# A change to a kernel

A Trainium2 kernel in raw Bass. Each change is traced through the code before it is run; then its result is given, and at the end why.

## The inputs

From the reference program:

~~~python
D_MODEL = 1024
BATCH = 1
SEQ = 2048
DEPTH = 1
DEC_BATCH = 1
DEC_SEQ = 32
PAST_LEN = 1024
CHUNK = 64
MIX_WIDTH = D_MODEL
SB_WIDTH = MIX_WIDTH // 2
SB_HEAD_DIM = 64
SB_HEADS = SB_WIDTH // SB_HEAD_DIM
POOL_WIDTH = MIX_WIDTH - SB_WIDTH
POOL_WINDOWS = (2, 4, 8, 16)
POOL_GROUPS = len(POOL_WINDOWS)
POOL_GC = POOL_WIDTH // POOL_GROUPS
POOL_HIST = max(POOL_WINDOWS) - 1
IN_WIDTH = 3 * SB_WIDTH + POOL_WIDTH
D_FF = -(-8 * D_MODEL // (3 * 256)) * 256
Q_BLOCK = 128
ALPHA = (2 * DEPTH) ** 0.25
BETA = (8 * DEPTH) ** -0.25
LN_EPS = 1e-5
kernel_name = "stickbreak_pool_hybrid_stream_step"
_drawn_inputs = setup_inputs
def setup_inputs(seed: int = 0) -> dict:
    key = jax.random.key(seed)
    ks = jax.random.split(key, 16)
    f32 = jnp.float32
    nrm = lambda k_, s: jax.random.normal(k_, s, f32)
    col_scale = jnp.concatenate([jnp.ones((2 * SB_WIDTH,), f32), jnp.full((SB_WIDTH,), BETA, f32),
                                 jnp.ones((POOL_WIDTH,), f32)])
    return {
        "x_prompt": nrm(ks[0], (BATCH, SEQ, D_MODEL)),
        "x_sample": nrm(ks[1], (DEC_BATCH, DEC_SEQ, D_MODEL)),
        "cache_k": nrm(ks[2], (DEC_BATCH, PAST_LEN, SB_HEADS, SB_HEAD_DIM)),
        "cache_v": nrm(ks[3], (DEC_BATCH, PAST_LEN, SB_HEADS, SB_HEAD_DIM)) * BETA,
        "state_pool": nrm(ks[4], (DEC_BATCH, POOL_HIST, POOL_WIDTH)),
        "w_in": nrm(ks[5], (D_MODEL, IN_WIDTH)) * (D_MODEL ** -0.5) * col_scale[None, :],
        "pool_w": nrm(ks[6], (POOL_GROUPS, POOL_GC, POOL_GC)) * (POOL_GC ** -0.5),
        "pool_scale": 1.0 + 0.02 * nrm(ks[7], (POOL_WIDTH,)),
        "w_out": nrm(ks[8], (MIX_WIDTH, D_MODEL)) * (MIX_WIDTH ** -0.5) * BETA,
        "ln1_g": 1.0 + 0.02 * nrm(ks[9], (D_MODEL,)),
        "ln1_b": 0.02 * nrm(ks[10], (D_MODEL,)),
        "w_gate": nrm(ks[11], (D_MODEL, D_FF)) * (D_MODEL ** -0.5),
        "w_up": nrm(ks[12], (D_MODEL, D_FF)) * (D_MODEL ** -0.5) * BETA,
        "w_down": nrm(ks[13], (D_FF, D_MODEL)) * (D_FF ** -0.5) * BETA,
        "ln2_g": 1.0 + 0.02 * nrm(ks[14], (D_MODEL,)),
        "ln2_b": 0.02 * nrm(ks[15], (D_MODEL,)),
    }
def setup_inputs(seed=0):
    import zlib
    import numpy as np
    out = dict(_drawn_inputs(seed))
    spreads = {}
    factors = {'cache_k': 20.968,
     'pool_scale': 22.05,
     'ln1_g': 2.813,
     'ln1_b': 2.873,
     'ln2_g': 8.238,
     'ln2_b': 8.231,
     'cache_v': 4.312}
    for name, (base, spread) in spreads.items():
        noise = np.random.default_rng([zlib.crc32(name.encode()), seed]).standard_normal(out[name].shape)
        drawn = base * np.exp(spread * noise) if base else spread * noise
        out[name] = __import__('jax').numpy.asarray(drawn.astype(out[name].dtype))
    for name, factor in factors.items():
        out[name] = (out[name] * factor).astype(out[name].dtype)
    return out
~~~

## The kernel

This version passes the check below. Parts that the changes do not touch are left out, as marked.

~~~python
import itertools
from collections import namedtuple
from contextlib import ExitStack, contextmanager
import concourse.bass as bass
from concourse import mybir
F32 = mybir.dt.float32
F32R = mybir.dt.float32r
ALU = mybir.AluOpType
ACT = mybir.ActivationFunctionType
P = 128
D = 1024
KD = D // P
SEQ = 2048
DEC = 32
# ... lines 15 to 29 left out
BLOCKS = 4
BT = 4
BW = BT * P
# ... lines 33 to 49 left out
ITEMS = list_items()
N = len(ITEMS)
BASE = [next(n for n in range(N) if ITEMS[n].block == b) for b in range(BLOCKS)] + [N]
def r32(ap):
    return ap.bitcast(F32)
def build(nc, x_prompt, x_sample, xT_prompt, xT_sample, cache_kT, cache_v, state_poolT, w_in, pool_w, pool_scaleT,
# ... lines 56 to 71 left out
    def sem(n):
        used.append(nc.alloc_semaphore(name=n))
        return used[-1]
    @contextmanager
    def phase():
        with ExitStack() as ctx:
# ... lines 78 to 81 left out
            with nc.Block() as block:
                @block.sync
                def _(sp):
# ... lines 85 to 89 left out
    def sb(ctx, n, shape, dt=F32):
        return ctx.enter_context(nc.sbuf_tensor(n, shape, dt))
    with top:
        passed = nc.alloc_semaphore(name="passed")
        bank = [top.enter_context(nc.psum_tensor(f"bank{i}", [P, 512], F32)) for i in range(8)]
# ... lines 95 to 100 left out
        with phase() as ctx:
            stream(nc, ctx, sem, sb, passed, bank, ident, ident_r, mask, mask_r, maskd_r, eps_t, qT_d, kT_d, kcT_d,
                   vp_d, vs_d, vc_d, mixT_d, xp, xs, xT_prompt, xT_sample, cache_kT, cv, state_poolT, w_in, pool_w,
                   pool_scaleT, w_out, ln1_g, ln1_b, w_gate, w_up, w_down, ln2_g, ln2_b, yp, ys, kp_out, vp_out, ks_out, vs_out, pp_out, ps_out)
def stream(nc, ctx, sem, sb, passed, bank, ident, ident_r, mask, mask_r, maskd_r, eps_t, qT_d, kT_d, kcT_d, vp_d, vs_d, vc_d,
           mixT_d, xp, xs, xT, xT_s, ckT, cv, state, w_in, pool_w, pool_scale, w_out, ln1_g, ln1_b, w_gate, w_up, w_down,
           ln2_g, ln2_b, yp, ys, kp_out, vp_out, ks_out, vs_out, pp_out, ps_out):
    XW = BW + DEC
    SAMPLE_ROWS, SAMPLE_COLS = slice(P - 2 * DEC, P - DEC), slice(XW + DEC - P, XW + DEC)
    LOW_ROWS, LOW_COLS = slice(P - DEC, P), slice(XW, XW + DEC)
# ... lines 111 to 114 left out
    PAIRS = FC // 2
# ... lines 116 to 121 left out
    stats, mv = sb(ctx, "stats", [P, BT + 1, 2, 6]), sb(ctx, "mv", [P, BT + 1, 2])
# ... lines 123 to 125 left out
        lo = sb(ctx, n, [P, *dims], F32R)
# ... lines 127 to 134 left out
    dw = [[sb(ctx, f"dw_hi{u}", [P, D], F32R), *twice(f"dw_lo{u}", (D,))] for u in range(2)]
    hT = [[sb(ctx, f"hT_hi{u}", [P, XW + DEC], F32R), *twice(f"hT_lo{u}", (XW,))] for u in range(2)]
    sb(ctx, "room", [P, ROOM // 4])
    room_end = nc.sbuf_base
    at = [0]
    def piece(n, dims, dt=F32R, rows=P):
        size = 4
        for x in dims:
            size *= x
        size = -(-size // 32) * 32
        at[0] += size
        assert at[0] <= ROOM
        return nc.alloc_sbuf_tensor_at(n, [rows, *dims], dt, offset=room_end - ROOM + at[0] - size)
    def again(n, dims, dt, rows=P):
        size = 4
        for d in dims:
            size *= d
        return nc.alloc_sbuf_tensor_at(n, [rows, *dims], dt, offset=room_end - ROOM + at[0] - size)
    k_st = [piece(f"k_st{u}", (BW,)) for u in range(RK)]
    v_st = [piece(f"v_st{u}", (BT, P)) for u in range(RV)]
    q_st = [piece(f"q_st{u}", (2, BW)) for u in range(2)]
    beta = [piece(f"beta{u}", (BW,), F32) for u in range(RB)]
    left = [piece(f"left{u}", (BW + 8,), F32) for u in range(RL)]
    aT = [[piece(f"aT{u}{j}", (BW,)) for j in range(2)] for u in range(2)]
    o_hi, o_lo = piece("o_hi", (BW,)), piece("o_lo", (BW,))
    o_t = again("o_t", (BW,), F32)
    o_top = nc.alloc_sbuf_tensor_at("o_top", [P, BW], F32, offset=room_end - ROOM + at[0] - 8 * BW)
    def rows_for(g):
        return slice(0, HD) if g % 2 == 0 else slice(HD, P)
    at[0] = 0
    mixT = [piece(f"mixT{j}", (KD, w)) for j, w in enumerate((XW + DEC, BW))]
    wo = []
    for u in range(2):
# ... lines 168 to 173 stand in the diff
        def tile(self, n, dims, dt=F32R, rows=P):
            size = 4
            for x in dims:
                size *= x
            t = nc.alloc_sbuf_tensor_at(n, [rows, *dims], dt, offset=self.at)
            self.at += -(-size // 32) * 32
            assert self.at <= self.end, n
            return t
# ... lines 182 to 186 left out
    slot3_room, acc_s_room = Places(gw3_from, 8 * KD * P), Places(acc_s_from, 4 * D)
    def staging(b, main, d_room, col_room):
        w, wide = (XW, S0 + DEC) if b == 0 else (BW, SEEN + BW)
        n = "first" if b == 0 else "later"
# ... lines 191 to 287 left out
    u_link, d_made, d_hi_done, d_lo_done = (sem(f"u_{n}") for n in ("link", "d", "d_hi", "d_lo"))
# ... lines 289 to 305 left out
    wo_hi, wo_lo, m_sums, m_added = (sem(n) for n in ("wo_hi", "wo_lo", "m_sums", "m_added"))
    bn, var, lnd, rs, centred, normed, shifted = (
        sem(f"n_{n}") for n in ("bn", "var", "ln", "rs", "centred", "normed", "shifted"))
    x_turned, x_hi, x_lo = (sem(f"x_{n}") for n in ("turned", "hi", "lo"))
    g_loaded = [sem(f"g_loaded{u}") for u in range(4)]
    d_loaded = [sem(f"d_loaded{u}") for u in range(2)]
    g_hi, g_lo, u_lo, d_hi, d_lo = (sem(n) for n in ("g_hi", "g_lo", "u_lo", "d_hi", "d_lo"))
    gate_up, sig, silu, prod, h_hi, h_lo, down, summed = (
        sem(f"f_{n}") for n in ("gate_up", "sig", "silu", "prod", "h_hi", "h_lo", "down", "sum"))
    y_stored, filled = sem("y_stored"), sem("filled")
    last_up, last_prod, last_hi, last_lo = (sem(f"last_{n}") for n in ("up", "prod", "hi", "lo"))
    folded = sem("folded")
    blank, made, cast = sem("c_blank"), sem("c_made"), sem("c_cast")
    gain_moved, end_normed, end_shifted = sem("end_gain"), sem("end_normed"), sem("end_shifted")
    GU_BANK, D_BANK, Z_BANK, T_BANK, O_BANK = 0, 2, 4, 6, 7
# ... lines 321 to 343 left out
    for n, it in enumerate(ITEMS):
        if n == it.macro:
# ... lines 346 to 348 left out
            if it.first:
                last = max(m for m in range(N) if ITEMS[m].group == it.group)
# ... lines 351 to 372 left out
        return next(g for g, (lo, hi) in enumerate(SEGMENTS) if lo <= n < hi)
    def tiles_of(b):
        return BT + (b == BLOCKS - 1)
    def tile(b, t):
        return acc_s[:, :] if t == BT else acc[b % 2][:, t, :]
    def rows_of(t):
        return SAMPLE_ROWS if t == BT else slice(0, P)
    def cols_of(t):
        return SAMPLE_COLS if t == BT else slice(t * P, t * P + P)
    LEAD, PIECES = 13, 10
    MIX_SUM, MIX_ADD = LEAD + 3, LEAD + 4
    def mix_count(b):
        return 4 * sum(tiles_of(a) for a in range(b))
# ... lines 386 to 390 left out
    LN = [(1, 0), (1, 1), (2, 0), (1, 2), (2, 1), (1, 3), (2, 2), (2, 3)]
    ln_tiles = [sum(tiles_of(b) for _, b in LN[:i]) for i in range(len(LN) + 1)]
# ... lines 393 to 403 left out
        total, before = sum(weights), 0
# ... lines 405 to 418 left out
    def gu_bank(g, n):
        return bank[(GU_BANK if n == 0 else Z_BANK) + g]
    d_before = [2 * PAIRS * sum(tiles_of(a) for a in range(b)) for b in range(BLOCKS + 1)]
    def downs_done(b, p):
        return d_before[b] + 2 * tiles_of(b) * (p + 1)
# ... lines 424 to 428 left out
    with nc.Block() as block:
        @block.sync
        def _(sp):
# ... lines 432 to 451 left out
            def load_v(j):
# ... lines 453 to 460 left out
                if it.sample and it.first:
                    sp.dma_start(r32(slot[0:DEC, 0, :]), r32(vs_d[ld.head])).then_inc(v_loaded[ld.slot], 16)
# ... lines 463 to 529 left out
            def load_parameters(which, b):
                i = ln_index(which, b)
                if i:
                    sp.wait_ge(shifted, ln_tiles[i])
                for dst, src in zip((gain, bias), (ln1_g, ln1_b) if which == 1 else (ln2_g, ln2_b)):
                    sp.dma_start(dst[:], src.rearrange("(a n) -> a n", a=1).broadcast_to([P, D])).then_inc(par_loaded, 16)
# ... lines 536 to 555 left out
            def load_wo(b, c):
                if c >= 2:
                    sp.wait_ge(m_sums, mix_count(b) + (c - 1) * tiles_of(b))
                sp.dma_start(wo[c % 2][2][:], w_out[c])\
                  .then_inc(wo_loaded[c % 2], 16)
            def mixing(b, m):
# ... lines 562 to 579 left out
                if m == MIX_SUM + 4 * nt and b < BLOCKS - 1:
                    sp.wait_ge(m_sums, mix_count(b + 1))
                    begin_segment(b + 1)
            def background(slot):
                for kind, b, s in due.get(slot, ()):
                    (attention, mixing)[kind](b, s)
            def load_gate(L):
# ... lines 587 to 589 left out
                    sp.wait_ge(gate_up, L - 3)
                elif L < 3:
                    sp.wait_ge(p_done, NP - 2 + L)
                else:
                    for kind in (KEY, VALUE):
                        sp.wait_ge(col_stored[kind], col_stored_before(4 * BLOCKS))
# ... lines 596 to 602 stand in the diff
                else:
# ... lines 604 to 610 stand in the diff
                sp.dma_start(dst, tile(b, t)[rows_of(t), :]).then_inc(y_stored, 16)
            def load_w(n):
                kind, c = place(n)[1:]
                if n >= 3:
                    sp.wait_ge(p_done, n - 2)
                sp.dma_start(gw[(n + 2) % 3][2][:], w_in[W_COLUMN[kind] + c])\
# ... lines 617 to 626 left out
            def store_pair(n, dst, row):
                b, u = n // 16, pair_of(n)
                for j in range(2):
                    sp.dma_start(r32(dst[j, row:row + P, b * BW:(b + 1) * BW]), r32(qk[b][u][j][:, 0:BW]))\
                      .then_inc(parts_stored[u], 16)
                    if b == 0:
                        sp.dma_start(r32(dst[j, row:row + P, SEQ:TOK]), r32(qk[b][u][j][:, BW:XW]))\
# ... lines 634 to 641 left out
            def store_columns(n):
# ... lines 643 to 646 left out
                if b == 0:
                    sp.dma_start(dst_s[c * P:(c + 1) * P, :], col[b][kind][:, BW:XW]).then_inc(col_stored[kind], 16)
# ... lines 649 to 663 left out
            def load_cached_keys(t):
                if t:
                    sp.wait_ge(vc_lo, t)
                c, half = divmod(t, 2)
                sp.dma_start(kin[:], ckT[c * P:(c + 1) * P, half * SBW:(half + 1) * SBW]).then_inc(kc_loaded, 16)
            def store_cached_keys(t):
                sp.wait_ge(kc_lo, t + 1)
                c, half = divmod(t, 2)
# ... lines 672 to 764 left out
            for half in range(2):
                cols = slice(half * 512, half * 512 + 512)
                sp.wait_ge(end_shifted, half + 1)
# ... lines 768 to 772 left out
        def _(pe):
            def scores(n, heads):
# ... lines 775 to 778 left out
                if 0 in heads:
# ... lines 780 to 783 left out
                    if it.block >= 1 and n - BASE[it.block] < 4:
                        pe.wait_ge(m_added, mix_count(it.block))
                for h in heads:
# ... lines 787 to 790 left out
                    for j in range(2):
                        last = h == len(keys) - 1 and j == 1
# ... lines 793 to 865 left out
            def mixing(b, m):
# ... lines 867 to 875 left out
                if mix_count(b) + j >= 2:
                    pe.wait_ge(m_added, mix_count(b) + j - 1)
                products = ((0, 0), (0, 1), (1, 0))[0:2 if t == BT else 3]
# ... lines 879 to 882 left out
                x.then_inc(m_sums, 1)
            def background(slot):
                for kind, g, s in due.get(slot - FIRST_HEADS, ()):
                    if kind == ATTENTION:
                        first_heads(g, s)
                for kind, g, s in due.get(slot - 1, ()):
                    if kind == ATTENTION:
                        turning(g, s)
                for kind, b, s in due.get(slot, ()):
                    (attention, mixing)[kind](b, s)
            def turn_x(b, t):
                pe.wait_ge(shifted, ln_tiles[ln_index(1, b)] + t + 1)
                if b:
                    pe.wait_ge(prod, 2 * PAIRS * b)
                else:
                    pe.wait_ge(p_vlo, 4 * BLOCKS)
                    pe.wait_ge(pooled_lo, 4 * BLOCKS)
                pe.wait_ge(x_lo, XP + BT * b + t)
                for k in range(KD):
                    m = pe.transpose(bank[(GU_BANK if b else D_BANK) + k // 4][:, (k % 4) * P:(k % 4 + 1) * P],
                                     tile(b, t)[:, k * P:(k + 1) * P], ident[:, :])
                m.then_inc(x_turned, 1)
            def product(b, s):
# ... lines 906 to 908 left out
                first, w = parts[part]
# ... lines 910 to 915 left out
                hi, lo, _ = gw[(n + 2) % 3]
# ... lines 917 to 948 left out
            def gate(b, p, e, g, i):
                pair = PAIRS * b + p
                L = 4 * pair + 2 * e + g
                if i == 0:
# ... lines 953 to 957 left out
                    if p == 0 and e == 0 and g == 0:
                        pe.wait_ge(x_lo, XP + BT * b + tiles_of(b))
                parts = chunks(b)
                work = [(n, k) for n in range(len(parts)) for k in range(KD)]
                for n, k in work[2 * len(parts) * i:2 * len(parts) * (i + 1)]:
                    first, w = parts[n]
                    for s, (a, x) in enumerate(((0, 0), (0, 1), (1, 0))):
                        m = pe.matmul(gu_bank(g, n)[:, 0:w], gw[L % 4][a][:, k, :], x1T[x][:, k, first:first + w],
# ... lines 966 to 970 left out
            def first_gate_and_up(i):
                half, g = divmod(i // 2, 2)
                if i == 2:
                    turn_x(0, BT - 1)
                if i % 2 == 0 and half == 0:
                    pe.wait_ge((g_lo, u_lo)[g], 1)
                    pe.wait_ge(p_evicted[g], NP // 2)
                if i % 2 == 0:
                    pe.wait_ge(x_lo, XP + 2 * half + 2)
                cols = slice(half * (BW // 2), (half + 1) * (BW // 2))
                for k in range(i % 2 * (KD // 2), (i % 2 + 1) * (KD // 2)):
                    for s, (a, x) in enumerate(((0, 0), (0, 1), (1, 0))):
                        m = pe.matmul(gu_bank(g, 0)[:, cols], gw[g][a][:, k, :], x1T[x][:, k, cols],
# ... lines 984 to 1013 stand in the diff
                    S = PS * b + s
                    if S == 8:
                        pe.wait_ge(made, 2)
                        pe.wait_ge(cast, 8)
                    if b == BLOCKS - 1 and s in (PS - 4, PS - 2):
                        turn_x(0, (s - PS + 4) // 2)
# ... lines 1020 to 1024 left out
                    background(next(slot))
            turn_x(0, 2)
            for b in range(BLOCKS):
                for p in range(PAIRS):
                    if b + p == 0:
                        for i in range(8):
                            first_gate_and_up(i)
                            background(next(slot))
                    else:
                        for i in range(4):
                            gate(b, p, 0, 0, i)
# ... lines 1036 to 1054 stand in the diff
            def attention(g, s):
                lo, hi = SEGMENTS[g]
                u = lo + s - AT_V - 1
                if lo <= u < hi and closes_group(u):
                    og = ITEMS[u].group
                    act.wait_ge(av_done, u + 1)
# ... lines 1061 to 1063 left out
                    to, src = o_t[rows, :], bank[O_BANK][HD:P, :]
                    if ITEMS[u].sample:
                        to, src = o_t[rows, 0:P].rearrange("d (h t) -> d h t", h=4), own_heads(bank[O_BANK][HD:P, 0:DEC])
                    act.activation(to, src, ACT.Copy).then_inc(o_low, 1)
                u = lo + s - AT_HI
                if lo <= u < hi:
# ... lines 1070 to 1073 left out
                    act.activation(aT[u % 2][0][:, cols], bank[t_at[u]][:, cols], ACT.Copy).then_inc(aT_hi, 1)
                n = lo + s - AT_BETA
                if lo <= n < hi:
                    it = ITEMS[n]
                    z = bank[z_at[n]][:, 0:it.width]
# ... lines 1079 to 1082 left out
                    act.activation(beta[n % RB][:, 0:it.width], z, ACT.Sigmoid).then_inc(beta_done, 1)
                    act.activation(z, z, ACT.Sigmoid, scale=-1.0).then_inc(rest_done, 1)
                u = lo + s - AT_V - 2
                if lo <= u < hi and closes_group(u):
                    og, w = ITEMS[u].group, P if ITEMS[u].sample else BW
                    act.wait_ge(o_sum, og + 1)
                    act.activation(o_hi[rows_for(og), 0:w], o_t[rows_for(og), 0:w], ACT.Copy).then_inc(o_hi_done, 1)
            def deviation(i, tiles, op):
                act.wait_ge(var, ln_tiles[i] + tiles.stop)
                act.preload_act_table_set("natural_log_exp_and_others")
                reciprocal_root(i, tiles, op)
            def reciprocal_root(i, tiles, op):
                act.wait_ge(var, ln_tiles[i] + tiles.stop)
                act.wait_ge(normed, ln_tiles[i] + (tiles.start if i == len(LN) - 1 else 0))
# ... lines 1097 to 1100 left out
            def norm(i, t, op):
                x = tile(LN[i][1], t)
                act.wait_ge(rs, op + 1)
                act.wait_ge(centred, ln_tiles[i] + t + 1)
                act.activation(x, x, ACT.Copy, scale=rstd[:, t:t + 1]).then_inc(normed, 1)
            def mixing(b, m):
                nt = tiles_of(b)
                for c in range(4):
                    if m == (LEAD, LEAD + 1, MIX_SUM + 2 * nt - 1, MIX_SUM + 3 * nt - 1)[c]:
                        act.wait_ge(wo_loaded[c % 2], 16 * (2 * b + c // 2 + 1))
                        hi, _, raw = wo[c % 2]
                        act.activation(hi[:], raw[:], ACT.Copy).then_inc(wo_hi, 1)
                i = ln_index(1, b)
                if m == norm_step(b) - 1:
                    deviation(i, slice(0, nt), i)
# ... lines 1116 to 1120 left out
            def background(slot):
                for kind, b, s in due.get(slot, ()):
                    (attention, mixing)[kind](b, s)
            def second_norm(b, p, group, i):
                if b and (p, group, i) == (1, 0, 3):
                    deviation(ln_index(2, b - 1), slice(0, BT), ln_index(2, b - 1))
                if b and (p, group, i) in NORM_AT:
                    norm(ln_index(2, b - 1), NORM_AT.index((p, group, i)), ln_index(2, b - 1))
            def gate_hi(L):
                act.wait_ge(g_loaded[L % 4], 16 * (L // 4 + 1))
# ... lines 1131 to 1141 stand in the diff
                else:
                    for u in range(2):
# ... lines 1144 to 1156 stand in the diff
                for q in range(2):
                    src = bank[at + q][:, :].rearrange("p (k n) -> p k n", k=4)
                    m = act.activation(x1T[0][:, 4 * q:4 * q + 4, cols], src[:, :, rows_of(t)], ACT.Copy)
                m.then_inc(x_hi, 1)
            def weights_hi(n):
                act.wait_ge(w_loaded[(n + 2) % 3], 16 * (n // 3 + 1))
                hi, _, raw = gw[(n + 2) % 3]
                act.activation(hi[:], raw[:], ACT.Copy).then_inc(w_hi, 1)
            def pieces_hi(b, x):
# ... lines 1166 to 1171 left out
                act.activation(x1T[0][x_part(b, x)], x_raw(b, x), ACT.Copy).then_inc(x_hi, 1)
            def whole(n):
# ... lines 1174 to 1179 left out
                for src, cols in evictions(b, n):
                    m = act.activation(col[b][kind][:, cols], src, ACT.Copy)
# ... lines 1182 to 1244 left out
            def cached_keys_hi(t):
# ... lines 1246 to 1248 left out
                act.activation(kparts[:, 0, :], kin[:], ACT.Copy).then_inc(kc_hi, 1)
# ... lines 1250 to 1286 left out
            for b in range(BLOCKS):
                for p in range(PAIRS):
# ... lines 1289 to 1318 left out
                    for i in range(4):
                        background(next(slot))
# ... lines 1321 to 1327 left out
                if b < BLOCKS - 1:
                    for d in range(2 * BT):
                        background(next(slot))
# ... lines 1331 to 1334 left out
                        if d == 2 * BT - 2 and tiles_of(b + 1) > BT:
                            turned_hi(XP + BT * (b + 1) + BT, GU_BANK, BT)
                else:
                    for n, (first, w) in enumerate(chunks(b)):
                        if n == 0:
                            act.wait_ge(last_prod, 1)
# ... lines 1341 to 1347 stand in the diff
            for half in range(2):
                act.activation(bank[Z_BANK + half][:], gain[:, half * 512:half * 512 + 512], ACT.Copy).then_inc(gain_moved, 1)
            act.preload_act_table_set("natural_log_exp_and_others")
            for t in range(BT):
                reciprocal_root(last, slice(t, t + 1), last + t)
                norm(last, t, last + t)
            reciprocal_root(last, slice(BT, BT + 1), last + BT)
            act.wait_ge(rs, last + BT + 1)
            for half in range(2):
                x = acc_s[:, half * 512:half * 512 + 512]
                act.wait_ge(centred, ln_tiles[last] + BT + 1)
                act.activation(x, x, ACT.Copy, scale=rstd[:, BT:BT + 1]).then_inc(end_normed, 1)
        @block.vector
        def _(dve):
            def attention(g, s):
                lo, hi = SEGMENTS[g]
                u = lo + s - AT_V - 1
                if lo <= u < hi and closes_group(u):
# ... lines 1366 to 1370 left out
                    to, src = o_top[rows, :], bank[O_BANK][0:HD, :]
                    if ITEMS[u].sample:
                        to, src = o_top[rows, 0:P].rearrange("d (h t) -> d h t", h=4), own_heads(bank[O_BANK][0:HD, 0:DEC])
# ... lines 1374 to 1378 left out
                if lo <= u < hi:
                    cols = columns(u)
                    dve.wait_ge(aT_hi, u + 1)
                    dve.tensor_tensor(aT[u % 2][1][:, cols], bank[t_at[u]][:, cols], r32(aT[u % 2][0][:, cols]),
                                      ALU.subtract).then_inc(aT_lo, 1)
                n = lo + s - AT_LEFT
                if lo <= n < hi:
# ... lines 1386 to 1390 left out
                    dve.tensor_tensor_scan(out[:, 0:w][:, ::-1], bank[z_at[n]][:, 0:w][:, ::-1],
                                           zero_t[:, 0:1].broadcast_to([P, w]), out[:, w:w + 1],
                                           ALU.mult, ALU.max).then_inc(left_done, 1)
                u = lo + s - AT_V - 2
                if lo <= u < hi and closes_group(u):
                    og, w = ITEMS[u].group, P if ITEMS[u].sample else BW
                    dve.wait_ge(o_hi_done, og + 1)
# ... lines 1398 to 1409 stand in the diff
                x = tile(LN[i][1], t)
                if t == 0:
                    dve.wait_ge(par_loaded, 32 * (i + 1))
                dve.wait_ge(var, ln_tiles[i] + t + 1)
                dve.scalar_tensor_tensor(x, x, mv[:, t, 0:1], gain[:], ALU.subtract, ALU.mult).then_inc(centred, 1)
            def fold(done):
                dve.tensor_copy(low[SAMPLE_ROWS, :], acc_s[LOW_ROWS, :]).then_inc(folded, 1)
                dve.wait_ge(folded, done + 1)
            def add_fold(done):
                dve.tensor_tensor(acc_s[SAMPLE_ROWS, :], acc_s[SAMPLE_ROWS, :], low[SAMPLE_ROWS, :], ALU.add).then_inc(folded, 1)
                dve.wait_ge(folded, done + 2)
            def mixing(b, m):
                nt = tiles_of(b)
                for c in range(4):
                    if m == (LEAD + 1, LEAD + 2, MIX_SUM + 2 * nt - 1, MIX_SUM + 3 * nt - 1)[c]:
                        dve.wait_ge(wo_hi, 4 * b + c + 1)
                        hi, lo, raw = wo[c % 2]
                        dve.tensor_tensor(lo[:], raw[:], r32(hi[:]), ALU.subtract).then_inc(wo_lo, 1)
                j = m - MIX_ADD
                if 0 <= j < 4 * nt:
                    c, t = divmod(j, nt)
                    if j == 0:
                        dve.wait_ge(x_loaded, 16 * (BT * (b + 1) + (nt > BT)))
                    dve.wait_ge(m_sums, mix_count(b) + j + 1)
# ... lines 1434 to 1438 left out
                if 0 <= t < BT:
                    dve.wait_ge(m_added, mix_count(b) + 3 * nt + t + 1)
                    statistics(i, t)
                if 0 <= t - 1 < BT:
                    centre(i, t - 1)
                if nt > BT:
                    if t == BT:
                        dve.wait_ge(m_added, mix_count(b) + 4 * nt)
                        fold(0)
                    if t == BT + 1:
                        add_fold(0)
                        dve.memset(acc_s[LOW_ROWS, :], 0.0).then_inc(folded, 1)
                    if t == BT + 2:
                        dve.wait_ge(folded, 3)
                        statistics(i, BT)
                    if t == BT + 3:
                        centre(i, BT)
            def background(slot):
                for kind, b, s in due.get(slot, ()):
                    (attention, mixing)[kind](b, s)
            def gate_lo(L):
                dve.wait_ge(g_hi, L + 1)
                dve.tensor_tensor(gw[L % 4][1][:], gw[L % 4][2][:], r32(gw[L % 4][0][:]), ALU.subtract)\
                   .then_inc(g_lo, 1)
            def times_gate(b, p, e):
# ... lines 1464 to 1470 stand in the diff
                pair = PAIRS * b + p
# ... lines 1472 to 1489 stand in the diff
                index = downs_done(b, p - 1) + d
                dve.wait_ge(down, index + 1)
                x = tile(b, t)[:, half * 512:half * 512 + 512]
                if p == 0:
                    m = dve.scalar_tensor_tensor(x, x, ALPHA, bank[D_BANK + index % 2][:], ALU.mult, ALU.add)
                else:
                    dve.wait_ge(summed, index - 2 * tiles_of(b) + 1)
                    m = dve.tensor_tensor(x, bank[D_BANK + index % 2][:], x, ALU.add)
                m.then_inc(summed, 1)
            def second_norm(b, p, group, i):
                if b and (p, group, i) in STATS_AT:
                    t = STATS_AT.index((p, group, i))
                    dve.wait_ge(summed, d_before[b] - 2 * BT + 2 * t + 2)
                    statistics(ln_index(2, b - 1), t)
                if b and (p, group, i) in CENTRE_AT:
                    centre(ln_index(2, b - 1), CENTRE_AT.index((p, group, i)))
            def weights_lo(n):
                dve.wait_ge(w_hi, n + 1)
                hi, lo, raw = gw[(n + 2) % 3]
                dve.tensor_tensor(lo[:], raw[:], r32(hi[:]), ALU.subtract).then_inc(first_w_lo, 1)
# ... lines 1510 to 1530 left out
            def link(m):
                m.then_inc(u_link, 1)
                dve.wait_ge(u_link, next(links))
# ... lines 1534 to 1564 left out
            def cached_keys_lo(t):
                dve.wait_ge(kc_hi, t + 1)
                dve.tensor_tensor(kparts[:, 1, :], kin[:], r32(kparts[:, 0, :]), ALU.subtract).then_inc(kc_lo, 1)
            def pieces_lo(b, x):
                dve.wait_ge(x_hi, x_before(b) + x + 1)
                to = x_part(b, x)
                dve.tensor_tensor(x1T[1][to], x_raw(b, x), r32(x1T[0][to]), ALU.subtract).then_inc(x_lo, 1)
# ... lines 1572 to 1590 left out
            for b in range(BLOCKS):
                for s in range(PS):
# ... lines 1593 to 1598 left out
                    if S == 4:
# ... lines 1600 to 1603 left out
                        for h in range(4):
                            span = slice(DEC * h, DEC * h + DEC)
                            dve.tensor_copy(maskd_r[span, 0:DEC], mask[span, span]).then_inc(cast, 1)
# ... lines 1607 to 1627 left out
                    if (b, s - 1) in KC_AT:
                        cached_keys_lo(KC_AT.index((b, s - 1)))
# ... lines 1630 to 1634 left out
            turned_lo(XP + 2, D_BANK, 2)
            dve.wait_ge(pooled, 4 * BLOCKS)
            dve.memset(acc_s[:], 0.0).then_inc(filled, 1)
            for b in range(BLOCKS):
                for p in range(PAIRS):
                    pair = PAIRS * b + p
                    more = pair + 1 < PAIRS * BLOCKS
                    for i in range(4):
                        if pair == 0 and i == 2:
                            turned_lo(XP + 3, D_BANK, 3)
                        background(next(slot))
                        if i == 0 and p:
                            times_up(b, p - 1, 1)
                        if i == 2 and p:
                            hidden_lo(b, p - 1, 1)
                        if i == 3:
                            gate_lo(4 * pair + 2)
# ... lines 1652 to 1658 stand in the diff
                        second_norm(b, p, 1, i)
# ... lines 1660 to 1666 stand in the diff
                        background(next(slot))
                        if i == 0:
                            times_up(b, p, 0)
                        if i == 1 and more:
                            gate_lo(4 * pair + 4)
                        if i == 2:
                            hidden_lo(b, p, 0)
                        second_norm(b, p, 2, i)
                    for i in range(4):
                        background(next(slot))
# ... lines 1677 to 1679 left out
                if b < BLOCKS - 1:
                    for d in range(2 * BT):
                        background(next(slot))
# ... lines 1683 to 1687 left out
                        add_down(b, PAIRS - 1, d)
                        if d == 2 * BT - 2 and tiles_of(b + 1) > BT:
                            turned_lo(XP + BT * (b + 1) + BT, GU_BANK, BT)
                else:
                    dve.wait_ge(silu, 2 * PAIRS * BLOCKS)
                    for n, (first, w) in enumerate(chunks(b)):
                        cols = slice(first, first + w)
                        if n == 0:
# ... lines 1696 to 1716 stand in the diff
                    x = tile(b, t)[:, half * 512:half * 512 + 512]
                    m = dve.scalar_tensor_tensor(x, x, mv[:, t, 0:1], bank[Z_BANK + half][:], ALU.subtract, ALU.mult)
                m.then_inc(centred, 1)
            for half in range(2):
                x = acc_s[:, half * 512:half * 512 + 512]
                dve.wait_ge(end_normed, half + 1)
                dve.tensor_tensor(x, x, bias[:, half * 512:half * 512 + 512], ALU.add).then_inc(end_shifted, 1)
        @block.gpsimd
        def _(pool):
# ... lines 1726 to 1732 left out
            def attention(g, s):
# ... lines 1734 to 1737 left out
                if n < hi:
# ... lines 1739 to 1741 left out
                    if it.first:
                        if n == lo and lo:
                            pool.wait_ge(m_sums, mix_count(it.block))
# ... lines 1745 to 1757 left out
                if lo <= n < hi:
# ... lines 1759 to 1761 left out
                    pool.tensor_tensor(x[:, 0:w], x[:, 0:w], left[n % RL][:, 1:w + 1], ALU.mult).then_inc(a_done, 1)
            def affine(i, t):
                x, done = tile(LN[i][1], t), ln_tiles[i] + t
# ... lines 1765 to 1773 left out
            def mixing(b, m):
# ... lines 1775 to 1777 left out
                if t == BT - 1 and tiles_of(b) > BT:
                    affine(ln_index(1, b), BT)
            def second_norm(b, p, group, i):
                if b and (p, group, i) in SHIFT_AT:
                    affine(ln_index(2, b - 1), SHIFT_AT.index((p, group, i)))
            def up_lo(L):
                pool.wait_ge(g_hi, L + 1)
# ... lines 1785 to 1791 stand in the diff
            def weights_lo(n):
                pool.wait_ge(w_hi, n + 1)
                hi, lo, raw = gw[(n + 2) % 3]
                pool.tensor_tensor(lo[:], raw[:], r32(hi[:]), ALU.subtract).then_inc(w_lo, 1)
            links = itertools.count(1)
            def link(m):
                m.then_inc(ladder_link, 1)
                pool.wait_ge(ladder_link, next(links))
            def ladder_step(n, x):
                b, kind, c = place(n)
                here, end = colu[b], S0 + DEC if b == 0 else SEEN + BW
# ... lines 1803 to 1820 left out
            def cached_values(t):
# ... lines 1822 to 1826 left out
                pool.tensor_tensor(vparts_c[:, :, 1, :], src, r32(vparts_c[:, :, 0, :]), ALU.subtract).then_inc(vc_lo, 1)
# ... lines 1828 to 1875 left out
            last = ln_index(2, BLOCKS - 1)
# ... lines 1877 to 1896 left out
def kernel(**inputs):
# ... lines 1898 to 1903 left out
    for name, laid in _laid_out(**{k: _np.asarray(v) for k, v in inputs.items()}).items():
        a = _np.ascontiguousarray(laid)
        arrays[f"in_{name}_dram"] = a
        args.append(nc.dram_tensor(f"in_{name}_dram", a.shape, _mybir.dt.from_np(a.dtype), kind="ExternalInput").ap())
    for i, shape in enumerate(_OUTS):
        args.append(nc.dram_tensor(f"out_{i}_dram", shape, _mybir.dt.float32, kind="ExternalOutput").ap())
# ... lines 1910 to 1917 left out
~~~

## The check

Each version is built for the chip and then run in the instruction-level simulator with its race detector on. The run must end, and the outputs must be finite and agree with the reference within bounds. A version can fail by a data race, a semaphore race, a deadlock, NaN or inf, wrong values, a read of memory that it has not written, or a refusal by the build. The simulator fills memory that was never written with NaN and refuses most reads of bytes that still belong to an earlier tile.

## Change 1, to the kernel above

~~~diff
--- before.py
+++ after.py
@@ -168,6 +168,21 @@
         hi, lo = piece(f"wo_hi{u}", (KD, QW)), piece(f"wo_lo{u}", (KD, QW))
         wo.append([hi, lo, again(f"wo_raw{u}", (KD, QW), F32)])
     low = nc.alloc_sbuf_tensor_at("low_rows", [P, D], F32, offset=room_end - ROOM)
+    at[0] = 4 * D
+    dw_last, hT_last = [], []
+    for u in range(2):
+        hi, lo = piece(f"dw_last_hi{u}", (D,)), piece(f"dw_last_lo{u}", (D,))
+        dw_last.append([hi, lo, again(f"dw_last_raw{u}", (D,), F32)])
+        hi, lo = piece(f"hT_last_hi{u}", (XW + DEC,)), piece(f"hT_last_lo{u}", (XW,))
+        hT_last.append([hi, lo, again(f"hT_last_raw{u}", (XW,), F32)])
+    def is_last(b, p):
+        return b == BLOCKS - 1 and p == PAIRS - 1
+    def is_packed(b, p):
+        return b == BLOCKS - 1 and p < PAIRS - 2
+    def hid(b, p):
+        return hT_last if is_last(b, p) else hT
+    def dws(b, p):
+        return dw_last if is_last(b, p) else dw
     class Places:
         def __init__(self, start, size):
             self.at, self.end = start, start + size
@@ -596,7 +611,11 @@
                     sp.wait_ge(vc_stored, 16 * CT)
                 sp.dma_start(gw[L % 4][2][:], (w_gate, w_up)[g][f]).then_inc(g_loaded[L % 4], 16)
             def load_down(b, p):
-                if p:
+                if is_last(b, p):
+                    sp.wait_ge(m_sums, mix_count(BLOCKS))
+                    sp.wait_ge(folded, 2)
+                    sp.wait_ge(d_hi, 2 * (PAIRS * b + p))
+                elif p:
                     sp.wait_ge(down, downs_done(b, p - 1))
                 elif b:
                     sp.wait_ge(down, downs_done(b - 1, PAIRS - 1))
@@ -604,7 +623,7 @@
                     all_stored(BLOCKS - 1)
                 for e in range(2):
                     f = 2 * p + e
-                    sp.dma_start(dw[e][2][:], w_down[f * P:(f + 1) * P, :]).then_inc(d_loaded[e], 16)
+                    sp.dma_start(dws(b, p)[e][2][:], w_down[f * P:(f + 1) * P, :]).then_inc(d_loaded[e], 16)
             def store_y(b, t):
                 sp.wait_ge(shifted, ln_tiles[ln_index(2, b)] + t + 1)
                 dst = ys if t == BT else yp[b * BW + t * P:b * BW + (t + 1) * P, :]
@@ -984,30 +1003,46 @@
                                       start=k == 0 and s == 0, stop=k == KD - 1 and s == 2)
                 if half and i % 2:
                     m.then_inc(gate_up, 1)
+            def down_products(b, p, d, index, first, last):
+                t, half = divmod(d, 2)
+                products = ((0, 0), (0, 1), (1, 0))
+                if t == BT:
+                    products = ((0, 0), (0, 1)) if is_packed(b, p) else ((0, 0), (1, 0), (0, 1))
+                for e in range(2):
+                    for a, w in products:
+                        cols = slice(XW + DEC - P, XW) if a and t == BT else cols_of(t)
+                        m = pe.matmul(bank[D_BANK + index % 2][0:cols.stop - cols.start, :], hid(b, p)[e][a][:, cols],
+                                      dws(b, p)[e][w][:, half * 512:half * 512 + 512],
+                                      start=first and e + a + w == 0, stop=last and e == 1 and (a, w) == products[-1])
+                return m
             def downs(b, p, d):
                 pair = PAIRS * b + p
-                t, half = divmod(d, 2)
                 index = downs_done(b, p - 1) + d
-                final = pair == PAIRS * BLOCKS - 1
                 if d == 0:
                     pe.wait_ge(d_lo, 2 * pair + 2)
-                    if final:
-                        pe.wait_ge(h_lo, 2 * pair + 1)
-                        pe.wait_ge(last_lo, 1)
-                if d == (4 if final else 0):
                     pe.wait_ge(h_lo, 2 * pair + 2)
                 if index >= 2:
                     pe.wait_ge(summed, index - 1)
-                products = ((0, 0), (0, 1), (1, 0))
-                if t == BT:
-                    products = ((0, 0), (0, 1)) if p < PAIRS - 1 else ((0, 0), (1, 0), (0, 1))
-                for e in range(2):
-                    for a, w in products:
-                        cols = slice(XW + DEC - P, XW) if a and t == BT else cols_of(t)
-                        m = pe.matmul(bank[D_BANK + index % 2][0:cols.stop - cols.start, :], hT[e][a][:, cols],
-                                      dw[e][w][:, half * 512:half * 512 + 512],
-                                      start=e + a + w == 0, stop=e == 1 and (a, w) == products[-1])
-                m.then_inc(down, 1)
+                down_products(b, p, d, index, True, True).then_inc(down, 1)
+            def last_downs():
+                b, p = BLOCKS - 1, PAIRS - 2
+                pair = PAIRS * b + p
+                base = downs_done(b, p - 1)
+                for d0 in range(0, 2 * tiles_of(b), 2):
+                    for d in (d0, d0 + 1):
+                        if d == 0:
+                            pe.wait_ge(d_lo, 2 * pair + 2)
+                            pe.wait_ge(h_lo, 2 * pair + 2)
+                        pe.wait_ge(summed, base + d - 1)
+                        down_products(b, p, d, base + d, True, False)
+                    for d in (d0, d0 + 1):
+                        if d == 0:
+                            pe.wait_ge(d_lo, 2 * pair + 4)
+                            pe.wait_ge(h_lo, 2 * pair + 3)
+                            pe.wait_ge(last_lo, 1)
+                        if d == 4:
+                            pe.wait_ge(h_lo, 2 * pair + 4)
+                        down_products(b, p + 1, d, base + d, False, True).then_inc(down, 1)
             slot = itertools.count()
             for b in range(BLOCKS):
                 for s in range(PS):
@@ -1036,19 +1071,22 @@
                             background(next(slot))
                     if p:
                         for d in range(2 * tiles_of(b)):
-                            downs(b, p - 1, d)
+                            if not is_last(b, p):
+                                downs(b, p - 1, d)
                             background(next(slot))
                     for e, g in ((0, 1), (1, 0), (1, 1)) if b + p else ((1, 0), (1, 1)):
                         for i in range(4):
                             gate(b, p, e, g, i)
                             background(next(slot))
+                if b == BLOCKS - 1:
+                    last_downs()
+                    continue
                 for d in range(2 * tiles_of(b)):
-                    if b < BLOCKS - 1:
-                        background(next(slot))
-                        if d % 2 == 0:
-                            turn_x(b + 1, d // 2)
+                    background(next(slot))
+                    if d % 2 == 0:
+                        turn_x(b + 1, d // 2)
                     downs(b, PAIRS - 1, d)
-                    if d == 2 * BT - 2 and b < BLOCKS - 1 and tiles_of(b + 1) > BT:
+                    if d == 2 * BT - 2 and tiles_of(b + 1) > BT:
                         turn_x(b + 1, BT)
         @block.scalar
         def _(act):
@@ -1131,11 +1169,14 @@
                 act.activation(gw[L % 4][0][:], gw[L % 4][2][:], ACT.Copy).then_inc(g_hi, 1)
             def down_hi(pair, e):
                 act.wait_ge(d_loaded[e], 16 * (pair + 1))
-                act.activation(dw[e][0][:], dw[e][2][:], ACT.Copy).then_inc(d_hi, 1)
+                hi, _, raw = dws(*divmod(pair, PAIRS))[e]
+                act.activation(hi[:], raw[:], ACT.Copy).then_inc(d_hi, 1)
             def sigmoid(b, p, e):
                 pair = PAIRS * b + p
                 act.wait_ge(gate_up, 4 * pair + 2 * e + 1)
-                if p:
+                if is_last(b, p):
+                    act.wait_ge(m_sums, mix_count(BLOCKS))
+                elif p:
                     act.wait_ge(down, downs_done(b, p - 1))
                 elif b:
                     act.wait_ge(down, downs_done(b - 1, PAIRS - 1))
@@ -1144,13 +1185,13 @@
                         act.wait_ge(parts_stored[u], stored_before[u][-1])
                     act.wait_ge(v_stored, v_stored_before(4 * BLOCKS))
                 for n, (first, w) in enumerate(chunks(b)):
-                    m = act.activation(hT[e][2][:, first:first + w], gu_bank(0, n)[:, 0:w], ACT.Sigmoid)
+                    m = act.activation(hid(b, p)[e][2][:, first:first + w], gu_bank(0, n)[:, 0:w], ACT.Sigmoid)
                 m.then_inc(sig, 1)
             def hidden_hi(b, p, e):
                 pair = PAIRS * b + p
                 w = XW if b == BLOCKS - 1 else BW
                 act.wait_ge(prod, 2 * pair + e + 1)
-                act.activation(hT[e][0][:, 0:w], hT[e][2][:, 0:w], ACT.Copy).then_inc(h_hi, 1)
+                act.activation(hid(b, p)[e][0][:, 0:w], hid(b, p)[e][2][:, 0:w], ACT.Copy).then_inc(h_hi, 1)
             def turned_hi(done, at, t):
                 act.wait_ge(x_turned, done - XP + 1)
                 cols = cols_of(t) if t < BT else slice(BW, XW)
@@ -1341,7 +1382,7 @@
                         else:
                             act.wait_ge(prod, 2 * PAIRS * BLOCKS)
                         cols = slice(first, first + w)
-                        act.activation(hT[1][0][:, cols], hT[1][2][:, cols], ACT.Copy).then_inc((last_hi, h_hi)[n], 1)
+                        act.activation(hid(BLOCKS - 1, PAIRS - 1)[1][0][:, cols], hid(BLOCKS - 1, PAIRS - 1)[1][2][:, cols], ACT.Copy).then_inc((last_hi, h_hi)[n], 1)
             last = ln_index(2, BLOCKS - 1)
             act.wait_ge(par_loaded, 32 * (last + 1))
             act.wait_ge(prod, 2 * PAIRS * BLOCKS)
@@ -1398,12 +1439,15 @@
                     rows = rows_for(og)
                     dve.tensor_tensor(o_lo[rows, 0:w], o_t[rows, 0:w], r32(o_hi[rows, 0:w]), ALU.subtract)\
                        .then_inc(o_lo_done, 1)
+            def half_statistics(i, t, half):
+                return dve.bn_stats(stats[:, t, half, :], tile(LN[i][1], t)[:, half * 512:half * 512 + 512])
             def statistics(i, t):
-                b, x = LN[i][1], ln_tiles[i] + t
                 for half in range(2):
-                    m = dve.bn_stats(stats[:, t, half, :], tile(b, t)[:, half * 512:half * 512 + 512])
+                    m = half_statistics(i, t, half)
                 m.then_inc(bn, 1)
-                dve.wait_ge(bn, x + 1)
+                aggregate(i, t)
+            def aggregate(i, t):
+                dve.wait_ge(bn, ln_tiles[i] + t + 1)
                 dve.sem_inc(passed, 1)
                 dve.bn_aggr(mv[:, t, :], stats[:, t, :, :].rearrange("p a b -> p (a b)")).then_inc(var, 1)
             def centre(i, t):
@@ -1464,7 +1508,7 @@
                 pair = PAIRS * b + p
                 dve.wait_ge(sig, 2 * pair + e + 1)
                 for n, (first, w) in enumerate(chunks(b)):
-                    h = hT[e][2][:, first:first + w]
+                    h = hid(b, p)[e][2][:, first:first + w]
                     m = dve.tensor_tensor(h, gu_bank(0, n)[:, 0:w], h, ALU.mult)
                 m.then_inc(silu, 1)
             def times_up(b, p, e):
@@ -1472,18 +1516,18 @@
                 dve.wait_ge(gate_up, 4 * pair + 2 * e + 2)
                 dve.wait_ge(silu, 2 * pair + e + 1)
                 for n, (first, w) in enumerate(chunks(b)):
-                    h = hT[e][2][:, first:first + w]
+                    h = hid(b, p)[e][2][:, first:first + w]
                     m = dve.tensor_tensor(h, gu_bank(1, n)[:, 0:w], h, ALU.mult)
                 m.then_inc(prod, 1)
             def hidden_lo(b, p, e):
                 pair = PAIRS * b + p
                 w = XW if b == BLOCKS - 1 else BW
                 dve.wait_ge(h_hi, 2 * pair + e + 1)
-                packed = b == BLOCKS - 1 and p < PAIRS - 1
+                packed = is_packed(b, p)
                 w = BW if packed else w
-                m = dve.tensor_tensor(hT[e][1][:, 0:w], hT[e][2][:, 0:w], r32(hT[e][0][:, 0:w]), ALU.subtract)
+                m = dve.tensor_tensor(hid(b, p)[e][1][:, 0:w], hid(b, p)[e][2][:, 0:w], r32(hid(b, p)[e][0][:, 0:w]), ALU.subtract)
                 if packed:
-                    m = dve.tensor_tensor(hT[e][0][:, LOW_COLS], hT[e][2][:, BW:XW], r32(hT[e][0][:, BW:XW]), ALU.subtract)
+                    m = dve.tensor_tensor(hid(b, p)[e][0][:, LOW_COLS], hid(b, p)[e][2][:, BW:XW], r32(hid(b, p)[e][0][:, BW:XW]), ALU.subtract)
                 m.then_inc(h_lo, 1)
             def add_down(b, p, d):
                 t, half = divmod(d, 2)
@@ -1652,7 +1696,8 @@
                         second_norm(b, p, 0, i)
                     if p:
                         for d in range(2 * tiles_of(b)):
-                            add_down(b, p - 1, d)
+                            if not is_last(b, p):
+                                add_down(b, p - 1, d)
                             background(next(slot))
                     for i in range(4):
                         background(next(slot))
@@ -1660,7 +1705,7 @@
                         if i == (1 if pair else 3):
                             times_gate(b, p, 0)
                         if i == 2 and b == BLOCKS - 1 and p == PAIRS - 1:
-                            dve.wait_ge(summed, downs_done(b, PAIRS - 2))
+                            dve.wait_ge(summed, downs_done(b, PAIRS - 3))
                             fold(3)
                             add_fold(3)
                     for i in range(4):
@@ -1696,21 +1741,23 @@
                             dve.wait_ge(last_up, 1)
                         else:
                             dve.wait_ge(gate_up, 4 * PAIRS * BLOCKS)
-                        dve.tensor_tensor(hT[1][2][:, cols], gu_bank(1, n)[:, 0:w], hT[1][2][:, cols], ALU.mult)\
+                        dve.tensor_tensor(hid(BLOCKS - 1, PAIRS - 1)[1][2][:, cols], gu_bank(1, n)[:, 0:w], hid(BLOCKS - 1, PAIRS - 1)[1][2][:, cols], ALU.mult)\
                            .then_inc((last_prod, prod)[n], 1)
                         if n == 0:
                             dve.wait_ge(last_hi, 1)
                         else:
                             dve.wait_ge(h_hi, 2 * PAIRS * BLOCKS)
-                        dve.tensor_tensor(hT[1][1][:, cols], hT[1][2][:, cols], r32(hT[1][0][:, cols]), ALU.subtract)\
+                        dve.tensor_tensor(hid(BLOCKS - 1, PAIRS - 1)[1][1][:, cols], hid(BLOCKS - 1, PAIRS - 1)[1][2][:, cols], r32(hid(BLOCKS - 1, PAIRS - 1)[1][0][:, cols]), ALU.subtract)\
                            .then_inc((last_lo, h_lo)[n], 1)
             b = BLOCKS - 1
             last = ln_index(2, b)
             for t in range(BT + 1):
                 for half in range(2):
-                    add_down(b, PAIRS - 1, 2 * t + half)
-                dve.wait_ge(summed, downs_done(b, PAIRS - 2) + 2 * t + 2)
-                statistics(last, t)
+                    add_down(b, PAIRS - 2, 2 * t + half)
+                    dve.wait_ge(summed, downs_done(b, PAIRS - 3) + 2 * t + half + 1)
+                    m = half_statistics(last, t, half)
+                m.then_inc(bn, 1)
+                aggregate(last, t)
                 dve.wait_ge(gain_moved, 2)
                 dve.wait_ge(var, ln_tiles[last] + t + 1)
                 for half in range(2):
@@ -1785,7 +1832,8 @@
                 pool.tensor_tensor(gw[L % 4][1][:], gw[L % 4][2][:], r32(gw[L % 4][0][:]), ALU.subtract).then_inc(u_lo, 1)
             def down_lo(pair, e):
                 pool.wait_ge(d_hi, 2 * pair + e + 1)
-                pool.tensor_tensor(dw[e][1][:], dw[e][2][:], r32(dw[e][0][:]), ALU.subtract).then_inc(d_lo, 1)
+                hi, lo, raw = dws(*divmod(pair, PAIRS))[e]
+                pool.tensor_tensor(lo[:], raw[:], r32(hi[:]), ALU.subtract).then_inc(d_lo, 1)
             def background(slot):
                 for kind, b, s in due.get(slot, ()):
                     (attention, mixing)[kind](b, s)
~~~

### Trace

**1. Hunks in order.**
- New `dw_last`, `hT_last` pieces in ROOM from byte 4096; helpers `is_last`, `is_packed`, `hid`, `dws`.
- `load_down`: the last pair waits on `m_sums`, `folded` and `d_hi` instead of `down`, and loads into `dw_last`.
- PE: `down_products` split out of `downs`; `last_downs` joins pairs PAIRS-2 and PAIRS-1 in one accumulation in banks 2 and 3. The last pair's iteration skips `downs`.
- ACT: `down_hi`, `sigmoid`, `hidden_hi` and the final copy use the new buffers; the last sigmoid waits on `m_sums`.
- DVE: split statistics; `hid` names; packing ends one pair earlier; `fold(3)` waits for PAIRS-3; final adds are numbered as PAIRS-2.
- Pool: `down_lo` uses `dws`.

**2. Space and aliases.** D_FF is 2816, so FC = 22 and PAIRS = 11. XW = 544. Per u: dw hi 4096, lo 4096, hT hi 576·4 = 2304, lo 2176, total 12672 bytes. Two of them from 4096 end at 29440. `mixT` alone takes 8·576·4 + 8·512·4 = 34816 and already satisfies `assert at[0] <= ROOM`, so the space exists. `low` is bytes 0 to 4095, disjoint from the new pieces. `again` lands on the preceding `lo` piece, so raw and lo coincide; hi is copied first and then `lo = raw - hi` is done in place, each side with equal extents.

**3. Do earlier users of those bytes finish first?** All new pieces lie inside the two `mixT` tensors, 0 to 34815. PE is their mixing reader, and `x.then_inc(m_sums, 1)` marks each finished sum. SP waits `m_sums >= mix_count(BLOCKS)` before the DMA, and ACT waits the same before the sigmoid into `hT_last`. DVE follows through `sig`, Pool through `d_hi`. The `mixT` loading lines are left out, but in the passing kernel PE must have waited for what it sums. Attention tensors in the same room precede `mixT`; that handover is also in omitted lines and unchanged.

**4. Can those waits hang?** Mixing of block 3 must precede `turn_x(3, ...)`, which runs at the end of block 2, because it waits on `shifted` for LN1 of block 3. So `m_sums` is complete and `folded` is at least 2 before block 3's pairs need them. DVE's own `fold(3)` comes later and does not feed these waits.

**5. Is `d_loaded` still unambiguous?** The last pair is 43. SP waits `d_hi >= 86`, meaning both copies of pair 42 were made after ACT waited `d_loaded[e] >= 16*43`. The pair 43 increment can therefore not fill an earlier wait. ACT uses `divmod(43, 11) = (3, 10)`, which selects `dw_last`; `divmod(42, 11) = (3, 9)` selects `dw`. Pool does the same.

**6. PE counts.** tiles_of(3) = 5, so 10 products per pair. `base = downs_done(3, 8)`, even. d=0: wait `summed >= base-1`, bank 2; d=1: `summed >= base`, bank 3. Both hold after the adds of pair 8. The second inner loop continues banks 2 and 3 without start and increments `down` to base+1 and base+2. d=4: `summed >= base+3`, bank 2, last read by add 2. d=8 and 9 are the sample tile: base+7 and base+8. DVE adds d=0 as soon as down is base+1, with nothing from PE required first, so no circle forms.

**7. Start bits.** `start=first and e + a + w == 0` clears one bank once; bank 2's second group comes after bank 3's start, a different bank. The Trainium skill's PSUM page says the clear covers only the bank that holds the output, so bank 2's partial sums survive. For the sample tile the first product has M=128 and the `(1, 0)` product M=96, covering rows already written. Stop falls on e=1 with `products[-1]`.

**8. Operand readiness.** For pair 42: `d_lo >= 86`, `h_lo >= 86`. For pair 43 at d=0: `d_lo >= 88`, `h_lo >= 87`, `last_lo >= 1`; at d=4: `h_lo >= 88`. These equal the old final values. `hidden_lo(3, 9, 1)` is called by DVE at i=2 of the last pair, earlier than the wait. `times_up(b, p-1, 1)` uses `hid(3, 9)`, the ordinary `hT`.

**9. Is every column of `hT_last` hi written?** `cols_of(BT)` is 448 to 575. ACT writes 0 to 543; `is_packed(3, 10)` is false, so nobody writes columns 544 to 575 under this name. For u=0 hi starts at 12288, so these columns are bytes 14464 to 14591: in `mixT0` (row 2304 bytes) that is k=6, columns 160 to 191. For u=1 hi starts at 24960, bytes 27136 to 27263: in `mixT1`, relative 8704, k=4, columns 128 to 159. Both are ordinary prompt columns of `mixT`, with finite data consumed by PE. Hence no never-written bytes, and the writes are ordered before the read. The tensors are fixed-address aliases, so no tile release is involved.

**10. Where does that stale data go?** Columns 544 to 575 are the stationary columns for output rows 96 to 127, `LOW_ROWS`. `fold(3)` and `add_fold(3)` have already drained them into `SAMPLE_ROWS` (64 to 95) before the first final add. The final store of the sample tile takes only `acc_s[SAMPLE_ROWS, cols]`. Rows are independent in statistics and normalisation, and remain finite. Pair 42 uses `hT` hi, whose columns 544 to 575 hold pair 41's packed remainder; it also lands after the fold.

**11. Is packing consistent with folding?** Packed pairs are p=0 to 8 of block 3. DVE waits `summed >= downs_done(b, 8)` before the fold, so all low rows are included. Pairs 9 and 10 produce the lo part for all of XW (`w = BW if packed else w`), and PE uses the `(1, 0)` product. No term is lost or doubled.

**12. Final DVE loop.** `add_down(b, 9, 0)`: index = base, wait `down >= base+1`, wait `summed >= base-9`, then add. The next wait is `summed >= base+1`, then bn_stats of half 0. Half 1 waits base+2; its bn_stats carries `bn`. The half 0 statistics are issued well before it, with an add and a wait between, and `aggregate` waits `ln_tiles + t + 1`. The count remains one per tile.

**13. Left-behind waits.** `down` and `summed` now end ten lower. The printed waits for the end of pair 42's ten in `load_down`, in `sigmoid` and before `fold(3)`, and those on the old last ten in the final loop, are all changed. Omitted lines of SP, ACT and Pool cannot be checked. The old `sigmoid` wait protected `hT` against pair 42's reading; with separate buffers no such reader exists. Banks 2 and 3 are not in `gu_bank` (0, 1, 4, 5), and `gain_moved` uses 4 and 5.

**14. Weighing.** The riskiest access is PE's read of unwritten `hT_last` hi columns. It is closed by the layout inside `mixT`, loaded and consumed before `m_sums`, and by the final store of `acc_s[SAMPLE_ROWS, cols]` dropping those rows. Remaining doubt lies in omitted waits and in how strictly the simulator treats aliased bytes. The forecast is a pass.

Verdict before the run: it passes the check (chance of passing: 80 in 100).

### Result

The version read memory that it had not written, or went out of bounds.

~~~text
RuntimeError: Attempt to read data for sbuf tensor hT_last_hi0_102 (id: 94) accessed memory that's potentially conflicting with
  - mixT0_90 (line 147, 
~~~

## Trying a fix

The message, cut after "(line 147,", reports a read through `hT_last_hi0` of bytes conflicting with `mixT0`. Step 9 found the columns but wrongly excused them by the old `mixT` data. For the sample tile `down_products` reads hi through `cols_of(BT)`, columns 448 to 575. ACT writes 0 to 543. `is_packed(3, 10)` is false, so `hidden_lo` writes no `LOW_COLS`, 544 to 575; at u=0 they are bytes 14464 to 14591, inside `mixT0`. The fault begins with `hid` selecting `hT_last`: `hT` kept an earlier pair's remainder there. Both `hT_last` hi tensors need those columns written after `mixT` is finished and before PE reads. Narrowing the product to 96 columns would instead end the group without its stop on rows 96 to 127.

~~~diff
--- before.py
+++ after.py
@@ -1524,4 +1524,7 @@
                 w = XW if b == BLOCKS - 1 else BW
                 dve.wait_ge(h_hi, 2 * pair + e + 1)
+                if is_last(b, p):
+                    for u in range(2):
+                        dve.tensor_copy(hT_last[u][0][:, LOW_COLS], zero_t[:, 0:1].broadcast_to([P, DEC]))
                 packed = is_packed(b, p)
                 w = BW if packed else w
~~~

Both zero writes precede DVE's `h_lo` increment to 87, which PE awaits before pair 43's first product. DVE has already waited for every `m_sums` count in `mixing`, so `mixT` is finished. No semaphore count or space total changes, and ACT's columns 0 to 543 are disjoint. Rows 96 to 127 gain zero from pair 43. The remaining risk is `zero_t`, whose allocation is left out, and a later fault hidden by this one. Chance of passing: 82 in 100.

The patched version passed the check.

The run confirms that initialising `LOW_COLS` under both new names removes the refused read; the patched version was not run on a chip. The patch makes the read one of written columns, as the check requires, and changes no output row that is stored. The copy for u=1 was not tested alone. The try's "would instead end the group without its stop" holds only while pair 42 keeps 128 columns: narrowing both pairs opens no group on rows 96 to 127.

## Why change 1 failed

The deciding rule is the check's own: most reads of bytes that still belong to an earlier tile are refused, and this matmul operand's read was one of them. Finite data left there under another name does not make the read legal. In the passing kernel the last pair read `hT[e][0]`, whose tail columns earlier packed pairs had written under that same name.

On a chip, not run, the code suggests no harm from the old read: those stationary columns feed only output rows 96 to 127, `fold(3)` has already run, and the final store of the sample tile takes only `acc_s[SAMPLE_ROWS, cols]`.

The trace in hindsight. Step 9 found the place and the bytes, then closed it wrongly: "Hence no never-written bytes, and the writes are ordered before the read. The tensors are fixed-address aliases, so no tile release is involved." The order that it states holds; it assumed that finite data left under another name is readable, although it had itself recorded that "nobody writes columns 544 to 575 under this name".

Step 10 traced the numerical effect, which does not bear on an ownership check. Step 8 matched the semaphore counts and did not compare the extent written with the extent read. Step 14 named the access as the riskiest and excused it by layout and by discarded rows. The offsets in steps 2 and 9 recount correctly, and the patched version keeps the layout and the semaphore counts unchanged.

To carry over. When a change moves an operand to a new tensor laid over old bytes, compare the columns each read takes with those written under the new name. Tail columns that the old tensor inherited from earlier passes are not carried over, and discarding the resulting rows does not satisfy the checker.
